# A change to a kernel

A Trainium2 kernel in raw Bass. Each change is traced through the code before it is run; then its result is given, and at the end why.

## The inputs

From the reference program:

~~~python
D_MODEL = 1024
BATCH = 1
SEQ = 512
DEPTH = 1
CHUNK = 64
MIX_WIDTH = D_MODEL
LRU_WIDTH = MIX_WIDTH // 2
ATT_WIDTH = MIX_WIDTH - LRU_WIDTH
LRU_BLOCKS = 8
LRU_BLOCK_W = LRU_WIDTH // LRU_BLOCKS
CONV_W = 4
LRU_C = 8.0
ATT_HEADS = 8
ATT_HEAD_DIM = ATT_WIDTH // ATT_HEADS
Q_BLOCK = 128
D_FF = -(-8 * D_MODEL // (3 * 256)) * 256
IN_COLS = 2 * LRU_WIDTH + 3 * ATT_WIDTH
EPS = 1e-6
GRID_W = 64
HEAD_DIM = 64
NA_HEADS = 8
NA_KH_MAX = 8
NA_KW = 16
NA_QBLK = 16
NA_BAND = 2 * NA_KW
NA_W = NA_HEADS * HEAD_DIM
GQA_HEADS = 8
GQA_KV_HEADS = 2
GQA_QBLK = 128
ROPE_THETA = 10000.0
GQA_Q_W = GQA_HEADS * HEAD_DIM
GQA_KV_W = GQA_KV_HEADS * HEAD_DIM
MEM_TOKENS = 256
MEM_HEADS = 4
MEM_HEAD_DIM = 128
MEM_W = MEM_HEADS * MEM_HEAD_DIM
N_BRANCH = 3
BRANCH_WIDTH = 512
GATE_W = N_BRANCH * D_MODEL
IN_W = 3 * NA_W + GQA_Q_W + 2 * GQA_KV_W + MEM_W + GATE_W
N_EXPERTS = 16
EC_CAPACITY_FACTOR = 2
D_FF_EXPERT = 1024
LN_EPS = 1e-5
RMS_EPS = 1e-6
NEG_INF = -1e30
def setup_inputs(seed=0):
    out = dict(first_inputs(seed))
    for name, value in second_inputs(seed + 1).items():
        if name != "x":
            out[name + "_2"] = value
    return out
def setup_inputs(seed=0):
    import zlib
    import numpy as np
    out = dict(_drawn_inputs(seed))
    spreads = {}
    factors = {'b_rg': 8.0,
     'b_ig': 8.0,
     'b_gate_2': 8.0,
     'na_rpb_2': 28.167,
     'gqa_q_gain_2': 8.0,
     'gqa_k_gain_2': 8.0,
     'ln2_b_2': 2.751}
    for name, (base, spread) in spreads.items():
        noise = np.random.default_rng([zlib.crc32(name.encode()), seed]).standard_normal(out[name].shape)
        drawn = base * np.exp(spread * noise) if base else spread * noise
        out[name] = __import__('jax').numpy.asarray(drawn.astype(out[name].dtype))
    for name, factor in factors.items():
        out[name] = (out[name] * factor).astype(out[name].dtype)
    return out
~~~

## The kernel

This version passes the check below. Parts that the changes do not touch are left out, as marked.

~~~python
from contextlib import ExitStack
import numpy as np
import concourse.bass as bass
from concourse import mybir
P = 128
S = 512
D = 1024
KT = D // P
TT = S // P
UC = 256
DFF = 2816
E = 16
CAP = 64
DFE = 1024
M = 256
QE = 4
RS = 13
EARLY = 2
HALVED = 4
AFTER_LOGITS = 30
IN_X = (22, 26)
ALPHA = 2.0 ** 0.25
NEG = -1e30
# ... lines 24 to 26 left out
ALU = mybir.AluOpType
ACT = mybir.ActivationFunctionType
AX = mybir.AxisListType.X
C_ID, C_LT, C_NEG, C_NAM, C_ONE, C_TC = 0, 128, 256, 384, 480, 608
C_EPS6, C_EPS5, C_COS, C_SIN, C_IOTA = 612, 613, 614, 742, 870
C_N1 = C_IOTA
C_N = C_IOTA + S
V_GMIX, V_GFFN, V_CW, V_CB, V_BRG, V_BIG, V_LAM, V_GLRU, V_GATT, V_BG, V_GQ = 0, 8, 16, 32, 36, 40, 44, 48, 52, 56, 80
V_N = 80 + 128
class Step:
    def __init__(self, kind, counts, after=None, kw=None, dst=None, src=None,
                 u=None, w=None, c0=0, K=KT, mode=None, evac=None, nt=S, row0=0, who=(), r0=0,
                 dh=None, dl=None, nf=0, T=TT, k0=0, cols=UC, scale=None, perm=False, f32=False, const=1.0, n0=0,
                 d=0, grow=None, rows=None,
                 att=None, h=0, half=0, n=0, hs=(), qt=(), nkt=(), a=None):
        self.kind, self.counts, self.after, self.kw, self.dst, self.src = kind, counts, after, kw, dst, src
# ... lines 43 to 51 left out
def number(plan):
    at = {}
    for st in plan:
        st.at = dict(at)
        for s, n in st.counts.items():
            at[s] = at.get(s, 0) + n
        st.end = dict(at)
    return at
def build(nc, x, w_in, w_out, w_ffn_in, w_ffn_out, mem, w_in2, w_memkv, w_branch, w_out2, w_router,
# ... lines 61 to 63 left out
    def at(name, kb, shape, dt=F32):
        return nc.alloc_sbuf_tensor_at(name, shape, dt, offset=base + int(kb * 1024), align_bytes=32)
    def sem(name):
        return ctx.enter_context(nc.semaphore(name))
    XH = at("XH", 0, [P, KT, S], F32R)
    XL = at("XL", 16, [P, KT, S], F32R)
    YSQ = at("YSQ", 24, [P, 4, S])
    X2T = at("X2T", 0, [P, KT, S])
    WH = at("WH", 32, [P, 2, KT * UC], F32R)
    WL = at("WL", 48, [P, 2, KT * UC], F32R)
    AH = at("AH", 64, [P, KT, S], F32R)
    AL = at("AL", 80, [P, KT, S], F32R)
    XN = at("XN", 64, [P, TT, D])
    MH = at("MH", 144.5, [P, KT, M], F32R)
    ML = at("ML", 152.5, [P, KT, M], F32R)
    LX = at("LX", 64, [P, 4, 3 + S])
    LTH = at("LTH", 64, [P, 4, S])
    LG = at("LG", 72.25, [P, 4, S])
    LC = at("LC", 80.5, [P, 4, S])
    LI = at("LI", 88.5, [P, 4, S])
    YL_ = at("YL_", 80.5, [P, 4, S])
    SE = at("SE", 64, [P, 2, 2, S])
    SK = at("SK", 72, [P, 2, 2, S])
    SC = at("SC", 201.5, [P, 2, S + 1])
    MSK = at("MSK", 205.5625, [P, S])
    SQ = at("SQ", 80, [P, P])
    YAL = at("YAL", 88.5, [P, 4, S], F32R)
    YH2 = at("YH2", 64, [P, 4, S], F32R)
    YL2 = at("YL2", 80, [P, 4, S], F32R)
    TMP = at("TMP", 189.5, [P, 4, S])
    VN = at("VN", 72, [P, TT, 512])
    GQT = at("GQT", 88, [P, TT, 512])
    R0 = 96.5
    LR = at("LR", R0 + 40, [P, 4, S])
    MEMT = at("MEMT", R0 + 40, [P, 2, D])
    RAW = at("RAW", R0, [P, 2, KT * UC])
    RING = [at(f"RING{i}", kb, [P, 2048]) for i, kb in enumerate((*(R0 + 8 * i for i in range(8)), 181.5, 189.5, 197.5, 56, 16))]
    ONCE = {n: [at(f"ONCE{n}{h}", kb, [P, 1024]) for h, kb in enumerate(kbs)]
            for n, kbs in ((15, (36, 28)), (34, (48, 52)), (AFTER_LOGITS, (24, 32)), (38, (40, 44)))}
    QT = at("QT", R0 + 16, [P, 4, S])
    KTT = at("KTT", R0 + 24, [P, 4, S])
    VT = at("VT", R0 + 32, [P, TT, 512])
    YAH = at("YAH", R0 + 40, [P, 4, S], F32R)
    FG = at("FG", R0 + 16, [P, 2, S])
    FP = at("FP", R0 + 20, [P, 2, S])
    VB = at("VB", R0 + 32, [P, 4, 2, 512])
    QG = at("QG", R0 + 16, [P, 4, S])
    KG = at("KG", R0 + 24, [P, 2, S])
    QM = at("QM", R0 + 32, [P, 4, S])
    RT = at("RT", R0 + 48, [P, 3, 640])
    GFIN = at("GFIN", R0 + 24, [P, D])
    LN1R = at("LN1R", 8, [P, 2, D])
    RES = at("RES", 64, [P, TT, D])
    LGP = at("LGP", 32, [P, S])
    SEL = at("SEL", 34, [P, E])
    LNC = at("LNC", 180.9375, [P, 2, KT])
    GT = [at(f"GT{i}", kb, [P, 2, 2, S]) for i, kb in enumerate((72, 88, R0 + 40))]
    MG = at("MG", R0 + 48, [P, KT, S])
    X = at("X", 160.5, [P, TT, D])
    ONCE.update({n: [X[:, 2 * i + h, :] for h in range(2)] for i, n in enumerate(IN_X)})
    B48 = at("B48", 160.5, [P, 8, 8, 48])
    CST = at("CST", 176.5, [P, C_N1])
    VEC = at("VEC", 180, [P, V_N])
    ST = at("ST", 181, [P, 128])
    MKT = at("MKT", 181.5, [P, 4, M])
    MV = at("MV", 185.5, [P, 2, 512])
    PB = at("PB", 189.5, [P, 2, 2, S])
    SN = PB[:, :, :, M:]
    PT = at("PT", 197.5, [P, 4, 256])
    KVT = at("KVT", 201.5, [P, TT, 256])
    BD = at("BD", 201.5, [P, 2, 4, P])
    YH3 = at("YH3", 160.5, [P, 4, S], F32R)
    YL3 = at("YL3", 168.5, [P, 4, S], F32R)
    RTOK = at("RTOK", 0, [P, TT, 34], F32R)
    SLOT = at("SLOT", 0.5625, [P, TT, E])
    CHO = at("CHO", 1, [P, 2, TT, E], F32R)
    CSUM = at("CSUM", 1.5, [P, 2, TT, E])
    LTR = at("LTR", 2, [P, P], F32R)
    ONR = at("ONR", 2.5, [P, P], F32R)
    GX = at("GX", 3, [P, 2, 34])
    THR = at("THR", 3.375, [32, 1])
    OHT = at("OHT", 4, [P, TT, QE * CAP], F32R)
    XS = [at(f"XS{i}", kb, [P, KT, QE, CAP]) for i, kb in enumerate((8, 48))]
    SS = at("SS", 24, [P, 2, S], F32R)
    HT = at("HT", 28, [P, 2, KT, P])
    SG = at("SG", 36, [P, DFE])
    YHM = at("YHM", 40, [P, D], F32R)
    YLM = at("YLM", 44, [P, D], F32R)
    YH7 = at("YH7", 8, [P, D], F32R)
    YL7 = at("YL7", 12, [P, D], F32R)
    JUNK = at("JUNK", 48, [P, 4, 512])
    IOTA = at("IOTA", 205.5, [P, S])
    GCOL = at("GCOL", 180.8125, [P, E // 2])
    ICOL = at("ICOL", 180.875, [P, E // 2])
    IDR = at("IDR", 180, [P, P], F32R)
    LN2R = at("LN2R", 0, [P, 2, D])
    AF = at("AF", 12, [32, 256])
    VAL = at("VAL", 14, [32, CAP])
    VSW = at("VSW", 14.25, [32, CAP])
    VMX = at("VMX", 14.5, [32, CAP])
    WR = at("WR", 34.25, [P, KT, 32])
    LGT = at("LGT", 15.5, [P, TT, E])
    X2H = at("X2H", 64, [P, TT, D], F32R)
    X2L = at("X2L", 80, [P, TT, D], F32R)
    ps = [ctx.enter_context(nc.psum_tensor(f"bank{i}", [P, 512], F32)) for i in range(8)]
    LIN, SB, TR, PV = ps[0:3], ps[3:5], ps[5:7], ps[7]
    TXB = [TR[0], TR[1], SB[0], SB[1]]
    ident = CST[:, C_ID:C_ID + P]
    ROWS = CST[0:16, C_LT:C_LT + 256]
# ... lines 173 to 175 left out
    def vec(c, n=1):
        return VEC[:, c:c + n]
    raw_in = [sem(f"raw_in{i}") for i in range(2)]
    names = """w_hi w_lo res evA evD act_hi act_lo tx_ps tx_hi tx_lo ms sd rc nrm conv gmm sig ysm w0_hi w0_lo
               lexp lgl lt lm2 lsq lin lrec ysq yn yhi ylo qk mx e_ab msk p tr ptA ptD pv o rope rxn rope_p
               ms_hi ms_lo saved band0 band1 x2h x2l lgp lgs afp af top ixp rtok cols colg rcp pn ohi t1A t1D wrp xt_ps xtA xtD lgc lg2 sq ass rat lrs asq arc fms fsd fnr ftn fnrm""".split()
    names.extend(["rms_q", "rsd_q"])
    s = {n: sem(n) for n in names}
# ... lines 184 to 186 left out
    xd = nc.dram_tensor("x_saved", (S, D), F32, kind="Internal").ap().rearrange("(t p) d -> p t d", p=P)
    win_rpb = nc.dram_tensor("win_rpb", (16, 120, 48), F32, kind="Internal").ap()
# ... lines 189 to 193 left out
    def wait(e, name, values, less=0):
        v = values.get(name, 0) - less
        if v > 0:
            e.wait_ge(s[name], v)
# ... lines 198 to 201 left out
    def add(kind, counts, **kw):
        st = Step(kind, counts, **kw)
        plan.append(st)
        return st
    def unit(w, c0, K, mode, evac, dst=None, src="x", nt=S, row0=0, k0=0, split=0, **kw):
        nres = {"F": 2, "T": nt // 256, "wide": TT}[mode]
        sh = []
        for r in range(nres):
            if evac == "ffn":
                sh.append("act" if r == 0 else "dve")
            elif evac in ("accX", "mixX", "branch"):
                sh.append("dve")
            elif evac in ("gate", "naq", "scaled"):
                sh.append("act")
            else:
# ... lines 217 to 228 left out
    def rest(st, now=None):
        now = now or range(len(st.now), len(st.who))
        sh = [st.who[r] for r in now]
        more = add("rest", dict(res=len(sh), evA=sh.count("act"), evD=sh.count("dve")), a=st)
        more.now = now
        return more
    def in_two(*args, first=1, **kw):
        made = []
        return [lambda: made.append(unit(*args, split=first, **kw)), lambda: rest(made[0])]
    def in_parts(*args, parts, **kw):
        made = []
        def part(i):
            return lambda: rest(made[0], range(i, i + 1)) if i else made.append(unit(*args, split=1, **kw))
        return [part(i) for i in range(parts)]
    def take_banks(st):
        for r in range(len(st.who)):
            b = (len(results) if not lin_of else lin_of[-1] + 1) % (2 if narrow else 3)
            prev_of.append(max((i for i, c in enumerate(lin_of) if c == b), default=None))
            lin_of.append(b)
            results.append((st, r))
    def tx(src, dh, dl, nf, T, scale=None, perm=False, f32=False, const=1.0, **kw):
        st = add("tx", dict(tx_ps=nf, tx_hi=nf, tx_lo=0 if f32 else nf), src=src, dh=dh, dl=dl, nf=nf,
                 T=T, scale=scale, perm=perm, f32=f32, const=const, n0=len(txs), kw=kw)
        txs.extend([st] * nf)
        return st
    def rms(src, dst, d, grow=None, **kw):
        return add("rms", dict(sd=TT, rc=TT, nrm=TT), src=src, dst=dst, d=d, grow=grow, kw=kw)
    atts = []
    def attention(kind, heads, halves, fill, after):
# ... lines 258 to 274 left out
        def w_step(i):
            add("W", dict(p=2), a=mine[i])
        def x_step(i):
            add("X", dict(p=2), a=mine[i])
        def n_step(i):
            mine[i].norm = add("N", dict(rcp=1, pn=1), a=mine[i])
        def fill_step(i):
            for f in fill.get(i, ()):
                f()
        def t_step(i):
            add("T", dict(tr=1), a=mine[i])
        def c_step(i):
            mine[i].c = add("C", dict(ptA=1, ptD=int(mine[i].nkt[1] > 2)), a=mine[i])
        def o_step(i):
            mine[i].o = add("O", dict(pv=1, o=1, ohi=1, sq=int(kind == "stick")), a=mine[i])
        turn = (((s_step, 0), (w_step, 0), (t_step, 1), (c_step, 1), (o_step, 2), (fill_step, 0)) if kind == "stick" else
                ((s_step, 0), (o_step, 3), (t_step, 2), (c_step, 2), (x_step, 0), (n_step, 1), (fill_step, 0)))
        for i in range(n + max(lag for _, lag in turn)):
            for f, lag in turn:
                if f is fill_step or 0 <= i - lag < n:
                    f(i - lag)
# ... lines 296 to 298 left out
    def memk(j):
        return lambda: unit(w_memkv[0], UC * j, KT, "F", "copy", dst=lambda r: MKT[:, 2 * j + r, :], src="m", nt=M)
    def memv(j):
        return lambda: unit(w_memkv[0], 512 + UC * j, KT, "T", "copy", dst=lambda r: MV[:, :, UC * j:UC * j + UC],
                            src="m", nt=M)
# ... lines 304 to 314 left out
    def lg(j):
        return unit(win, 512 + UC * j, KT, "F", "copy", dst=lambda r: LG[:, 2 * j + r, :])
# ... lines 317 to 322 left out
    def made(args, kw, now):
        return unit(*args, **kw) if now else (args, kw)
    def queries(j, now=True):
        return made((win, 1024 + UC * j, KT, "F", "scaled"), dict(dst=lambda r: QT[:, 2 * j + r, :], scale=0.125), now)
    def keys(j, now=True):
        return made((win, 1536 + UC * j, KT, "F", "copy"), dict(dst=lambda r: KTT[:, 2 * j + r, :]), now)
    def vals(j, now=True):
        return made((win, 2048 + UC * j, KT, "T", "copy"),
                    dict(dst=lambda r: VT[:, 2 * r:2 * r + 2, UC * j:UC * j + UC]), now)
# ... lines 332 to 340 left out
    def norm_sum():
        st = add("lnorm", dict(res=1, evA=1, lrs=1), after=qkv[1], who=["act"], r0=len(results))
        take_banks(st)
    def out_half(j, h, unit=unit, **kw):
        return unit(w_out[0], 512 * j, 4, "wide", "accX", src=("xl", "ya")[h], row0=512 * h, part=h, **kw)
    def halves(part):
        return in_two(*part[0], **part[1])
# ... lines 348 to 359 left out
    rms(X, XN, D, after=plan[-1])
# ... lines 361 to 373 left out
    def naq(j):
        return (win2, UC * j, KT, "F", "naq"), dict(dst=lambda r: QT[:, 2 * j + r, :])
    def nak(j):
        return (win2, 512 + UC * j, KT, "F", "copy"), dict(dst=lambda r: KTT[:, 2 * j + r, :])
    def nav(j):
        return (win2, 1024 + UC * j, KT, "T", "copy"), dict(dst=lambda r: VN[:, 2 * r:2 * r + 2, UC * j:UC * j + UC])
    def gqm(j):
        return (win2, 2304 + UC * j, KT, "F", "scaled"), dict(dst=lambda r: QM[:, 2 * j + r, :], scale=float(P) ** -0.5)
    def gate_home(g, j):
        return MG[:, 2 * j:2 * j + 2, :] if g == 0 else GT[(2 * g + j // 2 - 2) % 3][:, j % 2, :, :]
    def gate(g, j):
        return (win2, 2816 + D * g + UC * j, KT, "F", "gate"), dict(g=g, j=j)
    def branch(g, j):
        return (w_branch[0, g], UC * j, 4, "F", "branch"), dict(src=f"y{g}", g=g, j=j)
    def whole(part):
        args, kw = part
        return unit(*args, **kw)
    def pieces_of(*parts):
        return [f for args, kw in parts for f in in_two(*args, **kw)]
    bands = []
    def na_band():
        bands.append(add("band", {f"band{len(bands) // 4}": 16 * 4}, half=len(bands) // 4, h=len(bands) % 4))
# ... lines 396 to 398 left out
    def rope_tile(t):
        add("rope", dict(rope=1, rxn=1, rope_p=1), half=t, after=kvu)
# ... lines 401 to 430 left out
    def msplit(f0, n):
        add("msplit", dict(ms_hi=n, ms_lo=n), n0=f0, n=n)
# ... lines 433 to 464 left out
    SRC = {"x": (XH, XL), "xl": (XH[:, 0:4], XL[:, 0:4]), "ya": (YAH, YAL), "m": (MH, ML), "a": (AH, AL), "y0": (YH2, YL2), "y1": (YH3, YL3),
           "y2": (YH2, YL2)}
    def bank_free(e, st, n):
        if prev_of[n] is not None:
            evacuated(e, prev_of[n])
        if lin_of[n]:
            wait(e, "e_ab", st.at)
        if lin_of[n] == 2:
            wait(e, "mx", st.at)
            wait(e, "p", st.at)
    class Chain:
        def __init__(self, e, name):
            self.e, self.s, self.n = e, sem(name), 0
        def link(self, ins):
            ins.then_inc(self.s, 1)
            self.n += 1
            self.e.wait_ge(self.s, self.n)
        def sign(self, ins):
            ins.then_inc(self.s, 1)
            self.n += 1
            return self.n
        def need(self, value):
            self.e.wait_ge(self.s, value)
    def pieces(a, b):
        bank = TR[b][:, :].rearrange("p (k q) -> p k q", k=2)
        if a.nkt[0] >= 2 * b + 2:
            return [(PT[:, 2 * b:2 * b + 2, :], bank)]
        return [(PT[:, 2 * b, :], bank[:, 0, :])]
    score_banks, score_prev = [], []
    for a in atts:
        turn = [3, 4, 2]
        for j in range(2):
            b = turn[(2 * a.n + j) % len(turn)]
            score_prev.append(max((i for i, c in enumerate(score_banks) if c == b), default=None))
            score_banks.append(b)
    def score_bank(a, j):
        return ps[score_banks[2 * a.n + j]]
    def evacuated(e, n):
        a, d = res_shares[n]
        if a:
            e.wait_ge(s["evA"], a)
        if d:
            e.wait_ge(s["evD"], d)
# ... lines 508 to 520 left out
    def shaped(st, bank):
        if st.mode == "F":
            return bank[:, :st.nt]
        if st.mode == "wide":
            return bank[:, :]
        return bank[:, :].rearrange("p (t c) -> p t c", t=2)
# ... lines 527 to 539 left out
    def rope_views():
        return (RT[:, 0, :].rearrange("p (h c) -> p h c", h=10),
                RT[:, 1, :].rearrange("p (i h c) -> p i h c", i=2, h=10),
                RT[:, 2, :].rearrange("p (i h c) -> p i h c", i=2, h=10))
    def rotate(engine, link, t, two, i, factors, op):
        xn = rope_views()[0]
        for n, col in enumerate(factors):
            f = CST[:, col + 32 * t:col + 32 * t + 32].unsqueeze(1).to_broadcast([P, 10, 32])
            ins = engine.tensor_tensor(two[:, n], xn[:, :, n::2], f, ALU.mult)
        link(ins)
        q = GQT[:, t, :].rearrange("p (h c) -> p h c", h=8)
        engine.tensor_tensor(q[:, :, i::2], two[:, 0, 0:8], two[:, 1, 0:8], op)
        kk = KVT[:, t, 0:128].rearrange("p (h c) -> p h c", h=2)
        return engine.tensor_tensor(kk[:, :, i::2], two[:, 0, 8:10], two[:, 1, 8:10], op)
    def tokens_first(st, f, bank, dst):
        t, g = divmod(f, 2)
        return bank.rearrange("p (f c) -> p f c", c=P), dst[:, 4 * g:4 * g + 4, t * P:t * P + P]
    QUADS = E // QE
    ring_in = [sem(f"ring_in{i}") for i in range(RS)]
    once_in = {n: sem(f"once_in{n}") for n in ONCE}
    used_half = sem("used_half")
    row1_ps, spread1, row_ps, spread, resid, whole = (sem(n) for n in "row1_ps spread1 row_ps spread resid whole".split())
    (used, oht, ssr, gth, xsc, su, hm, tp, hc, yh, yl, sct, acc) = (
        sem(n) for n in "used oht ssr gth xsc su hm tp hc yh yl sct acc".split())
    GU = [LIN[0], LIN[1], LIN[2], PV]
    YB = [[LIN[2], PV] if g % 2 else SB for g in range(E // 2)]
    FB = [LIN[0:2], [LIN[2], PV], TR, SB]
    gu_v = w_gu[0].rearrange("e (k p) f -> p (e k) f", p=P)
    dn_v = w_down[0].rearrange("e (i p k) d -> p (e i) (k d)", k=2, p=P)
    todo = [(kind, 2 * q + i) for q in range(QUADS) for kind in "GD" for i in range(2)]
    order = [(kind, g, c) for kind, g in todo for c in range(16 if kind == "G" else 8)]
    chunks = len(order)
    done_at = {(kind, g): n + 1 for n, (kind, g, c) in enumerate(order)}
    ringed = [n for n in range(chunks) if n not in ONCE]
    place_of = {n: r for r, n in enumerate(ringed)}
    def ring_place(n):
        return place_of.get(n)
    def weight(n, f):
        r = ring_place(n)
        return ONCE[n][f // 1024][:, f % 1024:f % 1024 + 512] if r is None else RING[r % RS][:, f:f + 512]
    LAST = E // 2 - 1
    FIN = (0, 2, 3, 1)
    last_in = [sem(f"last_in{h}") for h in range(2)]
    row_half, fsc, fct = sem("row_half"), sem("fsc"), sem("fct")
    def scattered_last(t, h):
        return 7 + h if t == FIN[-1] else 3 * h + FIN.index(t) + 1
    def experts_sp(sp):
        def source(n):
            kind, g, c = order[n]
            if kind == "G":
                return gu_v[:, 8 * (2 * g + c % 2) + c // 2, :]
            return dn_v[:, (2 * g + c % 2) * 4 + c // 2, :]
        def load(n):
            src, r = source(n), ring_place(n)
            if r is not None:
                sp.dma_start(RING[r % RS][:, :], src).then_inc(ring_in[r % RS], 16)
                return
            for h in range(2):
                if n == AFTER_LOGITS and h:
                    sp.wait_ge(s["lg2"], 1)
                sp.dma_start(ONCE[n][h][:, :], src[:, 1024 * h:1024 * h + 1024]).then_inc(once_in[n], 16)
        wait(sp, "pv", total)
        for r in (2, 3, 4, 8, 9, 10):
            load(ringed[r])
        wait(sp, "ms_hi", total)
        wait(sp, "ms_lo", total)
        for r in (5, 6, 7):
            load(ringed[r])
        wait(sp, "w_lo", total)
        for r in (0, 1):
            load(ringed[r])
        wait(sp, "res", total)
        for n in (*ringed[RS - 2:RS], 15, 34, 38, AFTER_LOGITS):
            load(n)
        sp.wait_ge(s["x2l"], TT)
        sp.wait_ge(s["xt_ps"], KT)
        for n in IN_X:
            load(n)
        def slot_free(n):
            sp.wait_ge(used, ringed[ring_place(n) - RS] + 1)
        for n in range(0, HALVED, 2):
            for h in range(2):
                sp.wait_ge(*((used, n + 2) if h else (used_half, n // 2 + 1)))
                for r in (RS + n, RS + n + 1):
                    src, c = source(ringed[r]), slice(1024 * h, 1024 * h + 1024)
                    sp.dma_start(RING[r % RS][:, c], src[:, c]).then_inc(ring_in[r % RS], 16)
        for n in ringed[RS + HALVED:-2]:
            slot_free(n)
            load(n)
        for h in range(2):
            for n in (chunks - 2, chunks - 1):
                if h == 0:
                    slot_free(n)
                src = dn_v[:, (2 * LAST + n % 2) * 4 + 3, :].rearrange("p (k d) -> p k d", k=2)
                slot = RING[ring_place(n) % RS][:, :].rearrange("p (k d) -> p k d", k=2)
                c = slice(512 * h, 512 * h + 512)
                sp.dma_start(slot[:, :, c], src[:, :, c]).then_inc(last_in[h], 16)
        both, left, right = slice(0, D), slice(0, 512), slice(512, D)
        for done, n, t, c in ((s["fnr"], 1, 0, both), (s["fnr"], 2, 3, both), (s["fnr"], 3, 2, left),
                              (s["fnrm"], 1, 1, left), (s["fnrm"], 2, 1, right), (s["fnr"], 4, 2, right)):
            sp.wait_ge(done, n)
            sp.dma_start(out[0].rearrange("(t p) d -> t p d", p=P)[t][:, c], X[:, t, c]).then_inc(out_in, 16)
        sp.wait_ge(out_in, 16 * 6)
    def experts_pool(pool, link):
# ... lines 644 to 653 left out
        for t in range(TT):
            nc.gpsimd.tensor_tensor(RES[:, t, :], RES[:, t, :], LN1R[:, 1, :], ALU.add).then_inc(resid, 1)
        for i, t in enumerate(FIN):
            pool.wait_ge(s["x2h"], TT + i + 1)
            nc.gpsimd.tensor_tensor(X2L[:, t, :], X[:, t, :], X2H[:, t, :].bitcast(F32),
# ... lines 659 to 665 left out
    def experts_act(act, chain):
        A = nc.scalar.activation
# ... lines 668 to 692 left out
        def outputs(g):
            act.wait_ge(s["colg"], g // 2 + 1)
            if g and g < LAST:
                act.wait_ge(sct, 8 * g)
            dst = YH7 if g == LAST else YHM
            for h in range(2):
                if g == LAST:
                    act.wait_ge(row_half, h + 1)
                A(dst[:, 512 * h:512 * h + 512], YB[g][h][:, :], ACT.Copy, scale=GCOL[:, g:g + 1]).then_inc(yh, 1)
        def residual_rows(q):
            act.wait_ge(row1_ps, q + 1)
            A(LN1R[:, q // 2, 512 * (q % 2):512 * (q % 2) + 512], LIN[q % 2][:, :], ACT.Copy,
              scale=ALPHA).then_inc(spread1, 1)
        def rows_spread(q):
            act.wait_ge(row_ps, q + 1)
            A(LN2R[:, q // 2, 512 * (q % 2):512 * (q % 2) + 512], TR[1][:, :], ACT.Copy).then_inc(spread, 1)
        def tokens(p, batches):
            for d in (2 * j + i for j in batches for i in range(2)):
                act.wait_ge(gth, KT * p + d + 1)
                bank = SB[d % 2][:, 0:QE * CAP]
                A(XS[p % 2][:, d, :, :], bank.rearrange("p (e c) -> p e c", e=QE), ACT.Identity,
                  scale=LNC[:, 0, d:d + 1], bias=LNC[:, 1, d:d + 1]).then_inc(xsc, 1)
        def gated(g):
            act.wait_ge(used, done_at["G", g])
            if g:
                act.wait_ge(tp, 2 * g)
            for h in range(2):
                A(SG[:, 512 * h:512 * h + 512], GU[h][:, :], ACT.Silu).then_inc(su, 1)
        def hidden(g):
            for i in range(2):
                act.wait_ge(tp, 2 * g + i + 1)
                A(HT[:, g % 2, 4 * i:4 * i + 4, :], TR[i][:, :].rearrange("p (f s) -> p f s", s=P),
                  ACT.Copy).then_inc(hc, 1)
        tokens(0, range(4))
        for kind, g in todo:
            if kind == "D":
                if g == 1:
                    tokens(1, range(1))
                if g == LAST - 3:
                    for q in range(4):
                        residual_rows(q)
                if g == LAST:
                    act.preload_act_table_set("sqrt_and_others")
                else:
                    act.wait_ge(used, done_at["D", g])
                outputs(g)
                continue
            if g == 2:
                tokens(1, range(1, 4))
            if g % 2 and 1 < g < LAST:
                tokens(g // 2 + 1, range(4))
            if g == LAST:
                A(IDR[:, :], ident, ACT.Copy)
                for t in FIN:
                    act.wait_ge(whole, t + 1)
                    A(X2H[:, t, :], X[:, t, :], ACT.Copy).then_inc(s["x2h"], 1)
                for q in range(4):
                    rows_spread(q)
            gated(g)
            hidden(g)
        def root(t):
            act.wait_ge(s["fms"], (0, 3, 1).index(t) + 1)
            A(ST[:, 4 + t:5 + t], ST[:, 97 + 2 * t:98 + 2 * t], ACT.Sqrt,
              bias=CST[:, C_EPS5:C_EPS5 + 1]).then_inc(s["fsd"], 1)
        def scaled(t, turn):
            act.wait_ge(fct, turn)
            A(X[:, t, :], X[:, t, :], ACT.Copy, scale=ST[:, 8 + t:9 + t]).then_inc(s["ftn"], 1)
        mean, part, square = ST[:, 100:101], ST[:, 72:74], ST[:, 74:77]
        for h in range(2):
            act.wait_ge(fsc, scattered_last(2, h))
            ins = A(JUNK[:, h, :], FB[2][h][:, :], ACT.Identity, scale=1.0 / D, accum_out=part[:, h:h + 1])
        chain.link(ins)
        chain.link(A(mean, part[:, 0:1], ACT.Identity, bias=part[:, 1:2]))
        root(0)
        for h in range(2):
            ins = A(JUNK[:, 2 + h, :], FB[2][h][:, :], ACT.Square, scale=-1.0, bias=mean, accum_out=square[:, h:h + 1])
        chain.link(ins)
        chain.link(A(square[:, 2:3], square[:, 0:1], ACT.Identity, bias=square[:, 1:2]))
        A(ST[:, 6:7], square[:, 2:3], ACT.Sqrt, scale=1.0 / D, bias=CST[:, C_EPS5:C_EPS5 + 1]).then_inc(s["fsd"], 1)
        scaled(0, 1)
        root(3)
        scaled(3, 2)
        scaled(2, 3)
        root(1)
    def experts_dve(dve, chain):
        V, link = nc.vector, chain.link
        for k in range(1, KT, 2):
            dve.wait_ge(s["xt_ps"], k + 1)
            V.tensor_scalar(X2T[:, k, :], TX8[k][:, :], LNC[:, 0, k:k + 1], LNC[:, 1, k:k + 1], ALU.mult,
                            ALU.add).then_inc(s["xtD"], 1)
        dve.wait_ge(s["lg2"], 1)
        lg = LIN[0][:, 0:TT * E].rearrange("p (t e) -> p t e", e=E)
        link(V.tensor_reduce(ST[:, 0:4], lg, AX, ALU.max))
        V.tensor_tensor(LGT[:, :, :], lg, ST[:, 0:4].unsqueeze(2).to_broadcast([P, TT, E]),
                        ALU.subtract).then_inc(s["lgs"], 1)
        dve.wait_ge(s["afp"], 1)
        link(V.tensor_reduce(ST[:, 4:8], LGT[:, :, :], AX, ALU.add))
        link(V.reciprocal(ST[:, 8:12], ST[:, 4:8]))
        V.tensor_tensor(LGT[:, :, :], LGT[:, :, :], ST[:, 8:12].unsqueeze(2).to_broadcast([P, TT, E]),
                        ALU.mult).then_inc(s["af"], 1)
        dve.wait_ge(s["ixp"], 1)
        found = SB[0][0:32, 0:256]
        for i in range(CAP // 8):
            r = slice(8 * i, 8 * i + 8)
            link(V.max(VAL[:, r], found))
            if i < CAP // 8 - 1:
                link(V.match_replace(AF[:, :], VAL[:, r], found, -1.0))
                found = AF[:, :]
        link(V.stream_shuffle(VSW[:, :], VAL[:, :], [(i + E) % 32 for i in range(32)]))
        link(V.tensor_tensor(VMX[:, :], VAL[:, :], VSW[:, ::-1], ALU.max))
        V.tensor_reduce(THR[:, :], VMX[:, :], AX, ALU.min).then_inc(s["top"], 1)
        dve.wait_ge(s["rtok"], 1)
        V.tensor_tensor(RTOK[:, :, 1 + E:1 + 2 * E], LGT[:, :, :], RTOK[:, :, 1:1 + E].bitcast(F32),
                        ALU.subtract).then_inc(s["rtok"], 1)
        dve.wait_ge(s["ixp"], 2)
        least = LIN[1][:, 0:E].unsqueeze(1).to_broadcast([P, TT, E])
        V.tensor_tensor(CHO[:, 0], LGT[:, :, :], least, ALU.is_gt)
        V.tensor_tensor(CHO[:, 1], LGT[:, :, :], least, ALU.is_equal).then_inc(s["top"], 1)
        dve.wait_ge(s["ixp"], 3)
# ... lines 812 to 815 left out
        def one_hot_tokens(p):
            for u in range(0, TT, 2):
                V.tensor_tensor(OHT[:, u:u + 2, :].rearrange("p t (e c) -> p t e c", c=CAP),
                                SLOT[:, u:u + 2, QE * p:QE * p + QE].unsqueeze(3).to_broadcast([P, 2, QE, CAP]),
                                IOTA[:, 1:1 + CAP].unsqueeze(1).unsqueeze(1).to_broadcast([P, 2, QE, CAP]),
                                ALU.is_equal).then_inc(oht, 1)
        def slot_columns(p):
            dve.wait_ge(s["cols"], p + 1)
            link(V.tensor_copy(GX[:, :, :], TR[1][:, 0:68].rearrange("p (j c) -> p j c", j=2)))
            V.tensor_copy(ICOL[:, 2 * p:2 * p + 2], GX[:, :, 0])
            for e in range(2):
                half = slice(CAP * e, CAP * e + CAP)
                gx = GX[half, :, :].rearrange("p j c -> p (j c)")
                c = 1 + QE * p + e
                ins = V.tensor_tensor(GCOL[half, 2 * p:2 * p + 2], gx[:, c:c + 37:36], gx[:, c + E:c + E + 37:36],
                                      ALU.add)
            ins.then_inc(s["colg"], 1)
            dve.wait_ge(s["colg"], p + 1)
        one_hot_tokens(0)
        slot_columns(0)
        def outputs(g):
            hi, lo = (YH7, YL7) if g == LAST else (YHM, YLM)
            for h in range(2):
                dve.wait_ge(yh, 2 * g + h + 1)
                c = slice(512 * h, 512 * h + 512)
                V.scalar_tensor_tensor(lo[:, c], YB[g][h][:, :], GCOL[:, g:g + 1],
                                       hi[:, c].bitcast(F32), ALU.mult, ALU.subtract).then_inc(yl, 1)
        def accumulate(g, k):
            dve.wait_ge(sct, 8 * g + k + 1)
            xs = X[:, k // 2, 512 * (k % 2):512 * (k % 2) + 512]
            if g == 0:
                V.tensor_copy(xs, TR[k % 2][:, :]).then_inc(acc, 1)
            else:
                V.tensor_tensor(xs, TR[k % 2][:, :], xs, ALU.add).then_inc(acc, 1)
        def gated(g):
            for h in range(2):
                dve.wait_ge(su, 2 * g + h + 1)
                sg = SG[:, 512 * h:512 * h + 512]
                V.tensor_tensor(sg, GU[2 + h][:, :], sg, ALU.mult).then_inc(hm, 1)
        def slots_of(g):
            V.tensor_scalar(SS[:, g % 2, :], IOTA[:, :], ICOL[:, g:g + 1], None, ALU.is_equal).then_inc(ssr, 1)
        for idx, (kind, x) in enumerate(todo):
            if kind == "G":
                if x == 2:
                    slot_columns(1)
                gated(x)
                if x % 2 and 1 < x < LAST:
                    slot_columns(x // 2 + 1)
                if x % 2 == 0 and x < LAST - 1:
                    dve.wait_ge(gth, KT * (x // 2 + 1))
                    one_hot_tokens(x // 2 + 1)
            else:
                outputs(x)
                if x < LAST - 1:
                    for k in range(2 * TT):
                        accumulate(x, k)
                if x == LAST - 2:
                    dve.wait_ge(acc, 8 * x + 8)
                    for t in range(TT):
                        dve.wait_ge(resid, t + 1)
                        V.tensor_tensor(X[:, t, :], X[:, t, :], RES[:, t, :], ALU.add).then_inc(whole, 1)
            if idx + 1 < len(todo) and todo[idx + 1][0] == "D":
                slots_of(todo[idx + 1][1])
        def moments(t):
            for h in range(2):
                dve.wait_ge(fsc, scattered_last(t, h))
                ins = V.bn_stats(ST[:, 48 + 12 * t + 6 * h:54 + 12 * t + 6 * h], FB[t][h][:, :])
            link(ins)
            V.bn_aggr(ST[:, 96 + 2 * t:98 + 2 * t],
                      ST[:, 48 + 12 * t:60 + 12 * t].rearrange("p (i c) -> p i c", i=2)).then_inc(s["fms"], 1)
            dve.wait_ge(s["fms"], (0, 3, 1).index(t) + 1)
        def centred(t, turn):
            for h in range(2):
                c = slice(512 * h, 512 * h + 512)
                dst = FB[t][h][:, :] if t == FIN[-1] else X[:, t, c]
                ins = V.scalar_tensor_tensor(dst, FB[t][h][:, :], ST[:, 96 + 2 * t:97 + 2 * t], LN2R[:, 0, c],
                                             ALU.subtract, ALU.mult)
            link(ins)
            dve.wait_ge(s["fsd"], turn)
            return V.reciprocal(ST[:, 8 + t:9 + t], ST[:, 4 + t:5 + t])
        dve.wait_ge(spread, 4)
        moments(0)
        centred(0, 1).then_inc(fct, 1)
        moments(3)
        centred(3, 3).then_inc(fct, 1)
        centred(2, 2).then_inc(fct, 1)
        moments(1)
        link(centred(1, 4))
        for h in range(2):
            c = slice(512 * h, 512 * h + 512)
            V.scalar_tensor_tensor(X[:, 1, c], FB[1][h][:, :], ST[:, 9:10], LN2R[:, 1, c],
                                   ALU.mult, ALU.add).then_inc(s["fnrm"], 1)
    def experts_pe(pe):
        T = nc.tensor
        for name in ("o", "p", "ptA", "ptD", "tx_hi", "tx_lo"):
            wait(pe, name, total)
        def transposed(k, t):
            return T.transpose(TX8[k][:, t * P:t * P + P], X[:, t, k * P:k * P + P], ident)
        def features_made(k):
            pe.wait_ge(s["xtD" if k % 2 else "xtA"], k // 2 + 1)
        for t in range(TT - 1):
            pe.wait_ge(s["t1A"], t + 1)
            for k in range(4):
                transposed(k, t)
        for name in ("evA", "evD"):
            wait(pe, name, total)
        for k in range(4, KT - 1):
            for t in range(TT - 1):
                transposed(k, t)
        pe.wait_ge(s["t1D"], 1)
        for k in range(KT - 1):
            transposed(k, TT - 1).then_inc(s["xt_ps"], 1)
        features_made(0)
        for t in range(TT):
            ins = transposed(KT - 1, t)
        ins.then_inc(s["xt_ps"], 1)
        pe.wait_ge(s["wrp"], 1)
        for k in range(KT):
            features_made(k)
            g = slice(32 * (k % 4), 32 * (k % 4) + 32)
            ins = T.matmul(PV[g, :], WR[:, k, :], X2T[:, k, :], start=k < 4, stop=k >= 4)
        ins.then_inc(s["lgp"], 1)
        pe.wait_ge(s["lgc"], 1)
        for t in range(TT):
            ins = T.matmul(LIN[0][:, E * t:E * t + E], LGP[:, t * P:t * P + P], SEL[:, :], start=True, stop=True)
        ins.then_inc(s["lg2"], 1)
# ... lines 942 to 980 left out
        def columns(p, scattered):
            if scattered:
                pe.wait_ge(acc, scattered)
            for j in range(2):
                for t in range(TT):
                    ins = T.matmul(TR[1][:, 34 * j:34 * j + 34], OHT[:, t, P * j:P * j + P], RTOK[:, t, :],
                                   start=t == 0, stop=t == TT - 1)
            ins.then_inc(s["cols"], 1)
        def scatter(g, k):
            t, c = slice(k // 2 * P, k // 2 * P + P), slice(512 * (k % 2), 512 * (k % 2) + 512)
            if k == 0:
                pe.wait_ge(yh, 2 * g + 2)
                pe.wait_ge(yl, 2 * g + 2)
                pe.wait_ge(ssr, g + 1)
            if k == 1:
                pe.wait_ge(s["colg"], min(g // 2 + 2, QUADS) if g > 1 else 1)
            if k >= 2:
                pe.wait_ge(acc, 8 * g + k - 1)
            T.matmul(TR[k % 2][:, :], SS[:, g % 2, t], YHM[:, c], start=True, stop=False)
            T.matmul(TR[k % 2][:, :], SS[:, g % 2, t], YLM[:, c], start=False, stop=True).then_inc(sct, 1)
        def residual(t):
            pe.wait_ge(s["x2h"], TT + FIN.index(t) + 1)
            pe.wait_ge(s["x2l"], TT + FIN.index(t) + 1)
            for h in range(2):
                c = slice(512 * h, 512 * h + 512)
                T.matmul(FB[t][h][:, :], IDR[:, :], X2H[:, t, c], start=True, stop=False)
                T.matmul(FB[t][h][:, :], IDR[:, :], X2L[:, t, c], start=False, stop=False)
        def late_scatter(g, t, halves=(0, 1)):
            hi, lo = (YH7, YL7) if g == LAST else (YHM, YLM)
            for h in halves:
                c = slice(512 * h, 512 * h + 512)
                T.matmul(FB[t][h][:, :], SS[:, g % 2, t * P:t * P + P], hi[:, c], start=False, stop=False)
                ins = T.matmul(FB[t][h][:, :], SS[:, g % 2, t * P:t * P + P], lo[:, c], start=False, stop=g == LAST)
                if g == LAST:
                    ins.then_inc(fsc, 1)
        def hidden(g, scattered):
            pe.wait_ge(hm, 2 * g + 2)
            if scattered:
                pe.wait_ge(acc, scattered)
            for f in range(KT):
                c = slice(f // 2 * 2 * P + f % 2, f // 2 * 2 * P + 2 * P, 2)
                ins = T.transpose(TR[f // 4][:, f % 4 * P:f % 4 * P + P], SG[:, c], ident)
                if f % 4 == 3:
                    ins.then_inc(tp, 1)
        def spread_row(bank, first, landed):
            for h in range(2):
                r = first + h
                ins = T.matmul(bank[:, 256 * h:256 * h + 256], ident[0:16, r:r + 1].to_broadcast([16, P]), ROWS[:, :],
                               start=True, stop=True)
            ins.then_inc(landed, 1)
        def landed(n):
            r = ring_place(n)
            if r is None:
                pe.wait_ge(once_in[n], 32)
            elif n < chunks - 2:
                pe.wait_ge(ring_in[r % RS], 16 * (r // RS + 1 + (r >= RS and r % RS < HALVED)))
# ... lines 1037 to 1081 left out
        for n, (kind, x, c) in enumerate(order):
# ... lines 1083 to 1096 left out
            if c % 2:
# ... lines 1098 to 1104 left out
                    pe.wait_ge(hc, 2 * x + 4)
                    columns(x // 2 + 1, 8 * scattered)
                if (kind, x) == ("D", LAST - 3) and c in (1, 5):
                    for h in range(2):
                        if c == 1:
                            pe.wait_ge(rows2_in, 16)
                            pe.wait_ge(su, 2 * LAST - 2)
                        else:
                            pe.wait_ge(spread1, h + 1)
                        spread_row(LIN[h], 4 * (c // 4) + 2 * h, row1_ps)
                if (kind, x) == ("G", LAST) and c > 8:
                    q = c // 2 - 4
                    if q:
                        pe.wait_ge(spread, q)
                    else:
                        pe.wait_ge(acc, 8 * scattered)
                        pe.wait_ge(hc, 2 * LAST)
                    spread_row(TR[1], 8 + 2 * q, row_ps)
                if prev and prev[0] == "D" and prev[1] < LAST - 1 and c < 7:
                    if c == 1:
                        pe.wait_ge(hc, 4 * (prev[1] // 2 + 1))
                    for k in ((0, 1, 2), (3, 4, 5), (6, 7))[c // 2]:
                        scatter(prev[1], k)
                    scattered = prev[1] + 1
                if (kind, x) == ("D", LAST - 1):
                    if c == 1:
                        pe.wait_ge(su, E)
                        residual(0)
                    if c == 5:
                        pe.wait_ge(hc, E)
                        pe.wait_ge(spread, 4)
                        residual(2)
                if (kind, x) == ("D", LAST):
                    if c == 1:
                        pe.wait_ge(ssr, LAST)
                        pe.wait_ge(yh, 2 * LAST)
                        pe.wait_ge(yl, 2 * LAST)
                        late_scatter(LAST - 1, 0)
                    if c == 3:
                        residual(3)
                        late_scatter(LAST - 1, 2)
        late_scatter(LAST - 1, 3)
        pe.wait_ge(ssr, E // 2)
        for h in range(2):
            pe.wait_ge(yh, E - 1 + h)
            pe.wait_ge(yl, E - 1 + h)
            for t in FIN[:-1]:
                late_scatter(LAST, t, (h,))
        residual(FIN[-1])
        late_scatter(LAST - 1, FIN[-1])
        late_scatter(LAST, FIN[-1])
    block = ctx.enter_context(nc.Block())
    xv = x[0].rearrange("(t p) d -> t p d", p=P)
    @block.sync
    def _(sp):
        for t in range(TT):
            sp.dma_start(X[:, t, :], xv[t]).then_inc(x_in[t], 16)
        for st in plan:
            if st.kind == "unit":
                u, K = st.u, st.K
                if u >= 2:
                    sp.wait_ge(s["w_lo"], u - 1)
                if u == 1:
                    sp.wait_ge(raw_in[0], 32)
                dst = RAW[:, u % 2, :K * st.cols].rearrange("p (k c) -> p k c", c=st.cols)
                if st.evac == "ffn":
                    for g in range(2):
                        src = st.w[:, g * DFF + st.c0:g * DFF + st.c0 + P].rearrange("(k p) c -> p k c", p=P)
                        sp.dma_start(dst[:, :, g * P:g * P + P], src).then_inc(raw_in[u % 2], 16)
                else:
                    src = st.w[st.row0:st.row0 + K * P, st.c0:st.c0 + st.cols].rearrange("(k p) c -> p k c", p=P)
                    for h in range(2):
                        kk = slice(h * K // 2, (h + 1) * K // 2)
                        sp.dma_start(dst[:, kk, :], src[:, kk, :]).then_inc(raw_in[u % 2], 16)
                if u == 1:
                    sp.dma_start(MEMT[:, :, :], mem[0].rearrange("(t p) d -> p t d", p=P)).then_inc(mem_in, 16)
                    for a, b in ((C_LT, C_ONE), (C_COS, C_N1)):
                        sp.dma_start(CST[:, a:b], consts[:, a:b]).then_inc(late_in, 16)
            elif st is router:
                experts_sp(sp)
    @block.gpsimd
    def _(pool):
        pool_chain = Chain(pool, "pool_chain")
        pool.memset(BD[:, :, :, :], 0.0).then_inc(bd0, 1)
        pool.wait_ge(bd0, 1)
        pool.wait_ge(raw_in[0], 32)
# ... lines 1191 to 1253 left out
    def _(act):
        chain = Chain(act, "act_chain")
        link = chain.link
        A = nc.scalar.activation
# ... lines 1258 to 1263 left out
        def split_hi(u):
            if u >= len(units) or u in begun:
                return
            begun.add(u)
            n = units[u].K * units[u].cols
            act.wait_ge(raw_in[u % 2], 32 * (u // 2 + 1))
            if u >= 2:
                act.wait_ge(s["res"], units[u - 1].r0)
            if u == 0:
                A(WH[:, 0, :n // 2], RAW[:, 0, :n // 2], ACT.Copy).then_inc(s["w0_hi"], 1)
                return
            A(WH[:, u % 2, :n], RAW[:, u % 2, :n], ACT.Copy).then_inc(s["w_hi"], 1)
        def evacuate(st, now):
# ... lines 1277 to 1282 left out
            for r in now.now:
# ... lines 1284 to 1298 left out
                elif st.evac == "naq":
                    ins = A(st.dst(r).rearrange("p (b c r) -> p r b c", b=4, c=16),
                            bank[:, :].rearrange("p (r b c) -> p r b c", r=8, b=4), ACT.Copy, scale=0.125)
                elif st.evac == "scaled":
                    ins = A(st.dst(r), bank[:, :], ACT.Copy, scale=st.kw["scale"])
                else:
                    ins = A(st.dst(r), shaped(st, bank), ACT.Copy)
                ins.then_inc(s["evA"], 1)
        def pre_scores(a):
            n = a.n
            if n == 0:
                act.wait_ge(s["lrec"], 1)
            for j in range(2):
                nk = a.nkt[j] * P
                if n >= 2:
                    act.wait_ge(s["p"], 2 * n + j - 3)
                act.wait_ge(s["qk"], 2 * n + j + 1)
                A(SK[:, n % 2, j, :nk], score_bank(a, j)[:, :nk], ACT.Sigmoid, scale=-1.0)
                A(SE[:, n % 2, j, :nk], score_bank(a, j)[:, :nk], ACT.Sigmoid).then_inc(s["e_ab"], 1)
        def exponentials(a):
            n = a.n
            if n >= 2:
                act.wait_ge(s["tr"], n - 1)
                wait(act, "rcp", a.at, 1)
            for j in range(2):
                nk = a.nkt[j] * P
                act.wait_ge(s["mx"], a.at.get("mx", 0) + j + 1)
                c = 2 * (n % 2) + j
                src = SN[:, n % 2, j, :] if a.att == "na" else score_bank(a, j)[:, :nk]
                A(PB[:, n % 2, j, :nk], src, ACT.Exp, bias=ST[:, 16 + c:17 + c],
                  accum_out=ST[:, 20 + c:21 + c]).then_inc(s["p"], 1)
# ... lines 1330 to 1456 left out
    def _(dve):
        chain = Chain(dve, "dve_chain")
        link = chain.link
        V = nc.vector
# ... lines 1461 to 1522 left out
        def deviation(t):
            dve.wait_ge(s["sd"], ln1.at.get("sd", 0) + t + 1)
            link(V.reciprocal(ST[:, 8 + t:9 + t], ST[:, 4 + t:5 + t]))
            V.tensor_scalar(ST[:, 12 + t:13 + t], ST[:, 96 + 2 * t:97 + 2 * t], ST[:, 8 + t:9 + t], -1.0,
                            ALU.mult, ALU.mult).then_inc(s["rc"], 1)
# ... lines 1528 to 1574 left out
        def output(a):
            n = a.n
            src, hi, lo = features(a)
            dve.wait_ge(s["ohi"], a.o.end["ohi"])
            if a.att == "stick":
                V.scalar_tensor_tensor(lo, src, vec(V_GATT + a.h), hi.bitcast(F32), ALU.mult,
                                       ALU.subtract).then_inc(s["o"], 1)
                return
            V.tensor_tensor(lo, src, hi.bitcast(F32), ALU.subtract).then_inc(s["o"], 1)
        def reciprocals(st):
            n = st.a.n
            c = 2 * (n % 2)
            dve.wait_ge(s["p"], 2 * n + 2)
            wait(dve, "pn", st.at, 1)
            V.reciprocal(ST[:, 24 + c:26 + c], ST[:, 20 + c:22 + c]).then_inc(s["rcp"], 1)
        def rope(st):
            H = 10
# ... lines 1592 to 1758 left out
    def _(pe):
        T = nc.tensor
        pe.wait_ge(consts_in, 32)
        def product(st, now):
# ... lines 1763 to 1774 left out
            if st.evac == "branch":
                wait(pe, "o", y_done[st.kw["g"]].end)
            i0 = plan.index(st)
            fresh = plan[i0 - 1] if i0 else None
            by_tiles = fresh is txx and st.mode == "T"
# ... lines 1780 to 1794 left out
            def tile_there(k):
                if step_by and k not in waited and k >= step_by[2]:
                    waited.add(k)
                    pe.wait_ge(step_by[0], step_by[1] + k - step_by[2])
# ... lines 1799 to 1832 left out
        def banks_idle(st):
            for name in ("ptA", "ptD", "tx_hi", "tx_lo", "sig"):
                wait(pe, name, st.at)
# ... lines 1836 to 1848 left out
        def scores(a, j):
            q, kk = qk(a, j)
            o = score_bank(a, j)[:, 0:a.nkt[j] * P]
            if a.att == "na":
                o = o.rearrange("p (r c) -> p r c", r=8)
            score_bank_free(pe, a, j)
            T.matmul(o, q, kk, start=True, stop=True).then_inc(s["qk"], 1)
        def square_sum(a):
            c = 256 + 4 * a.h + a.qt[0]
            pe.wait_ge(s["sq"], a.n + 1)
            return T.matmul(PV[:, c:c + 1], SQ[:, :], ones[:, 0:1], start=True, stop=True)
        def values(a, j, kt):
            h = a.hs[j]
            if a.att == "stick":
                return VT[:, kt, 64 * h:64 * h + 64]
            if a.att == "na":
                return VB[:, a.qt[j], kt, 64 * h:64 * h + 64]
            if a.att == "gqa":
                return KVT[:, kt, 128 + 64 * (h // 4):192 + 64 * (h // 4)]
            return MV[:, kt, P * h:P * h + P]
# ... lines 1869 to 1994 left out
def kernel(**inputs):
# ... lines 1996 to 1998 left out
    def cols(v):
        return v.reshape(-1, P).T
    conv = a["conv_w"][0].reshape(4, 4, P).transpose(2, 1, 0).reshape(P, 16)
    vecs = np.concatenate(
        [cols(a["norm_mix"]), cols(a["norm_ffn"]), conv, cols(a["conv_b"]), cols(a["b_rg"]), cols(a["b_ig"]),
         cols(a["lru_lambda"]), cols(a["norm_lru_out"]), cols(a["norm_att_out"]), cols(a["b_gate_2"]),
         np.tile(a["gqa_q_gain_2"], (P, 1)), np.tile(a["gqa_k_gain_2"], (P, 1))], axis=1)
# ... lines 2006 to 2014 left out
    args = {k: nc.dram_tensor(k, v.shape, F32, kind="ExternalInput").ap() for k, v in arrays.items()}
    args["out"] = nc.dram_tensor("out", (1, S, D), F32, kind="ExternalOutput").ap()
# ... lines 2017 to 2019 left out
~~~

## The check

Each version is built for the chip and then run in the instruction-level simulator with its race detector on. The run must end, and the outputs must be finite and agree with the reference within bounds. A version can fail by a data race, a semaphore race, a deadlock, NaN or inf, wrong values, a read of memory that it has not written, or a refusal by the build. The simulator fills memory that was never written with NaN and refuses most reads of bytes that still belong to an earlier tile. The race detector takes semaphore waits and drains, with what follows from them, as order. Queue order serves between TensorE's matmuls and transposes, except in the row-tile case below; on another engine it does not order a compute instruction's write after an earlier compute instruction's read, whatever the distance. It also counts as data races, when nothing orders them, two engines on one PSUM bank and 32-partition quadrant, reads included; two matmuls from different row tiles of one tiling mode into one bank and quadrant; and two Pool instructions in which different Q7 cores both read or both write the same 16 partitions, the cores being counted from each operand's start partition. A wait on an engine's compute instruction covers its earlier compute instructions. Most reads of SBUF or PSUM bytes last written under another tensor's name are refused, padding included.

## Change 1, to the kernel above

~~~diff
--- before.py
+++ after.py
@@ -578,11 +578,11 @@
         r = ring_place(n)
         return ONCE[n][f // 1024][:, f % 1024:f % 1024 + 512] if r is None else RING[r % RS][:, f:f + 512]
     LAST = E // 2 - 1
-    FIN = (0, 2, 3, 1)
+    FIN = (0, 3, 2, 1)
     last_in = [sem(f"last_in{h}") for h in range(2)]
     row_half, fsc, fct = sem("row_half"), sem("fsc"), sem("fct")
     def scattered_last(t, h):
-        return 7 + h if t == FIN[-1] else 3 * h + FIN.index(t) + 1
+        return 2 * FIN.index(t) + h + 1
     def experts_sp(sp):
         def source(n):
             kind, g, c = order[n]
@@ -758,19 +758,19 @@
             act.wait_ge(fct, turn)
             A(X[:, t, :], X[:, t, :], ACT.Copy, scale=ST[:, 8 + t:9 + t]).then_inc(s["ftn"], 1)
         mean, part, square = ST[:, 100:101], ST[:, 72:74], ST[:, 74:77]
+        root(0)
+        scaled(0, 1)
         for h in range(2):
             act.wait_ge(fsc, scattered_last(2, h))
             ins = A(JUNK[:, h, :], FB[2][h][:, :], ACT.Identity, scale=1.0 / D, accum_out=part[:, h:h + 1])
         chain.link(ins)
         chain.link(A(mean, part[:, 0:1], ACT.Identity, bias=part[:, 1:2]))
-        root(0)
+        root(3)
         for h in range(2):
             ins = A(JUNK[:, 2 + h, :], FB[2][h][:, :], ACT.Square, scale=-1.0, bias=mean, accum_out=square[:, h:h + 1])
         chain.link(ins)
         chain.link(A(square[:, 2:3], square[:, 0:1], ACT.Identity, bias=square[:, 1:2]))
         A(ST[:, 6:7], square[:, 2:3], ACT.Sqrt, scale=1.0 / D, bias=CST[:, C_EPS5:C_EPS5 + 1]).then_inc(s["fsd"], 1)
-        scaled(0, 1)
-        root(3)
         scaled(3, 2)
         scaled(2, 3)
         root(1)
@@ -891,15 +891,18 @@
                 ins = V.scalar_tensor_tensor(dst, FB[t][h][:, :], ST[:, 96 + 2 * t:97 + 2 * t], LN2R[:, 0, c],
                                              ALU.subtract, ALU.mult)
             link(ins)
+            return inverse(t, turn) if turn else None
+        def inverse(t, turn):
             dve.wait_ge(s["fsd"], turn)
             return V.reciprocal(ST[:, 8 + t:9 + t], ST[:, 4 + t:5 + t])
         dve.wait_ge(spread, 4)
         moments(0)
         centred(0, 1).then_inc(fct, 1)
         moments(3)
-        centred(3, 3).then_inc(fct, 1)
-        centred(2, 2).then_inc(fct, 1)
+        centred(3, 2).then_inc(fct, 1)
+        centred(2, None)
         moments(1)
+        inverse(2, 3).then_inc(fct, 1)
         link(centred(1, 4))
         for h in range(2):
             c = slice(512 * h, 512 * h + 512)
@@ -1140,16 +1143,20 @@
                         pe.wait_ge(yh, 2 * LAST)
                         pe.wait_ge(yl, 2 * LAST)
                         late_scatter(LAST - 1, 0)
-                    if c == 3:
-                        residual(3)
-                        late_scatter(LAST - 1, 2)
-        late_scatter(LAST - 1, 3)
         pe.wait_ge(ssr, E // 2)
-        for h in range(2):
+        def last_scatter(t, h):
             pe.wait_ge(yh, E - 1 + h)
             pe.wait_ge(yl, E - 1 + h)
-            for t in FIN[:-1]:
-                late_scatter(LAST, t, (h,))
+            late_scatter(LAST, t, (h,))
+        residual(3)
+        last_scatter(0, 0)
+        late_scatter(LAST - 1, 3)
+        last_scatter(0, 1)
+        for h in range(2):
+            last_scatter(3, h)
+        late_scatter(LAST - 1, 2)
+        for h in range(2):
+            last_scatter(2, h)
         residual(FIN[-1])
         late_scatter(LAST - 1, FIN[-1])
         late_scatter(LAST, FIN[-1])
~~~

### Trace

1. The hunks, in order.
- `FIN` goes from (0, 2, 3, 1) to (0, 3, 2, 1). It touches the order of the X2H and X2L splits and the counts on `x2h`, `x2l`, `whole`.
- `scattered_last` becomes `2 * FIN.index(t) + h + 1`: the waits on `fsc`.
- ScalarE tail: `root(0)` and `scaled(0, 1)` move to the front, `root(3)` moves ahead of the Square pass. This touches `fms`, `fsd`, `fct`, `ftn`, ST columns and FB[2].
- VectorE tail: `centred` is split, `centred(2, None)` runs without the `fsd` wait, and `inverse(2, 3)` follows `moments(1)`. This touches FB[2], `ST[:, 100:101]`, `fsd`, `fct`.
- TensorE tail: `residual(3)` and `late_scatter(LAST - 1, 2)` leave the loop, and the last scatters go tile by tile. This touches FB[0], FB[3], FB[2], FB[1], `fsc`, `yh`, `yl`.

2. Banks. `FB = [LIN[0:2], [LIN[2], PV], TR, SB]` gives FB[0] = banks 0 and 1, FB[1] = banks 2 and 7, FB[2] = banks 5 and 6, FB[3] = banks 3 and 4. LAST is 7. YB[6] is SB and YB[7] is banks 2 and 7.

3. Do the `fsc` counts match? Only `g == LAST` increments `fsc`. The new TensorE order gives (0,0) = 1, (0,1) = 2, (3,0) = 3, (3,1) = 4, (2,0) = 5, (2,1) = 6, (1,0) = 7, (1,1) = 8. The formula with the new FIN gives 1 and 2 for tile 0, 3 and 4 for tile 3, 5 and 6 for tile 2, 7 and 8 for tile 1. The two lists agree. The Trainium skill, "PSUM — Partial Sum Buffer", states that matmuls start and complete in program order, so each count names one matmul.

4. Does each accumulation group still open with `start=True` and close last? `residual(0)` and `residual(2)` stay in D of LAST - 1. Tile 3 runs `residual(3)`, then the LAST - 1 scatter, then the LAST scatter. Tile 2 gets LAST - 1 before LAST. `residual(3)` overwrites banks 3 and 4, which held YB[6]; `pe.wait_ge(yh, 14)` and `pe.wait_ge(yl, 14)` at `c == 1` of D LAST come earlier on the same queue and cover both readers. `residual(1)` overwrites YB[7] after `last_scatter` has waited for `yh` and `yl` at 16. The sums are complete and in order.

5. Does the new FIN keep the split counts? ScalarE writes X2H in the order 0, 3, 2, 1, each behind `whole` at t + 1. Pool follows with `x2h` at 5, 6, 7, 8 in the same order. `residual(2)` now needs 7 on both semaphores, `residual(3)` needs 6. These copies sit at G LAST on ScalarE, ahead of `gated(7)`, and depend only on `whole`, so TensorE gets them. The increment of `x2l` and the Pool code for `ftn` and `fnr` are partly left out and are not judged.

6. The `fsd` sequence. ScalarE now increments it in the order `root(0)` = 1, `root(3)` = 2, tile 2's Sqrt = 3, `root(1)` = 4. VectorE waits with `centred(0, 1)`, `centred(3, 2)`, `inverse(2, 3)`, `centred(1, 4)`. Each value names the right producer. `fct` rises in the order tile 0, 3, 2, matching `scaled(0, 1)`, `scaled(3, 2)`, `scaled(2, 3)`. `ftn` keeps the order 0, 3, 2.

7. Can the tail lock? VectorE: `moments(0)` needs `fsc` 2 and gives `fms` 1; ScalarE `root(0)` gives `fsd` 1; `centred(0, 1)` gives `fct` 1; `scaled(0, 1)` runs. ScalarE then needs `fsc` 5 and 6, which TensorE gives with no wait on this tail, since `outputs(7)` on both engines comes earlier. `moments(3)` gives `fms` 2, `root(3)` gives `fsd` 2, `centred(3, 2)` gives `fct` 2. ScalarE reaches `fsd` 3 with chain waits only. `moments(1)` gives `fms` 3 after `fsc` 8, `inverse(2, 3)` gives `fct` 3, and `root(1)` gives `fsd` 4. Every wait has a producer that can run, so there is no cycle.

8. Who writes what `centred(2, None)` reads? Its instruction is `V.scalar_tensor_tensor(dst, FB[t][h][:, :], ST[:, 96 + 2 * t:97 + 2 * t], ...)` with t = 2: banks 5 and 6 and `ST[:, 100:101]`. That column is `mean`, written by ScalarE in `chain.link(A(mean, part[:, 0:1], ACT.Identity, bias=part[:, 1:2]))`. The last VectorE wait before it is `dve.wait_ge(s["fsd"], 2)` in `centred(3, 2)`. Count 2 is `root(3)`, which ScalarE issues after the linked write of `mean`, and that write follows `act.wait_ge(fsc, 6)`. So the matmuls into banks 5 and 6, the Identity pass and `mean` are all ordered before the VectorE read. The values read are the finished ones.

9. Is the Square pass also ordered against it? ScalarE issues, directly after `root(3)`:
`A(JUNK[:, 2 + h, :], FB[2][h][:, :], ACT.Square, scale=-1.0, bias=mean, accum_out=square[:, h:h + 1])`
for h = 0 and 1. These read banks 5 and 6 on all 128 partitions, with no wait on VectorE before them. In the passing version VectorE ran `centred(3, 3)` first, and count 3 was `root(3)`, issued after the Square pass and tile 2's Sqrt, so `centred(2, 2)` read FB[2] only when ScalarE had left it. Now VectorE holds only `fsd` 2 when `centred(2, None)` starts, and the wait for 3 has moved into `inverse(2, 3)`, after `moments(1)`. Between the wait for 2 and the read stands one `reciprocal`, with no further wait.

10. The other direction gives no order either. ScalarE's last wait on VectorE before the Square pass is `fms` 2 in `root(3)`, incremented in `moments(3)`, two calls before `centred(2, None)`. Both engines are released by the same event, `root(3)`: ScalarE goes on to bank 5 and then bank 6, and VectorE, after the reciprocal, does the same. The Trainium skill, "PSUM — Partial Sum Buffer", reports that a ScalarE read and a VectorE read on one bank and quadrant collide, raise an error and return wrong data. The check counts that pair as a data race. Nothing orders these four reads on any schedule.

11. Remaining places. `scaled(0, 1)` reads X tile 0 behind `fct` 1, which follows the linked writes of `centred(0)`. `scaled(2, 3)` is behind `fct` 3, incremented after the linked writes to X tile 2. `inverse(2, 3)` reads `ST[:, 6:7]` behind `fsd` 3. VectorE reads banks 0 and 1 while TensorE writes banks 3 to 6, and reads banks 3 and 4 after `fsc` 3 and 4, each bank after its last matmul. No new tensor, shape or operand kind appears.

12. Weighing. The counts on `fsc`, `fsd`, `fct`, `x2h` agree, the build has nothing new to refuse, and no wait cycle exists. One fault is shown by the printed lines and holds on every schedule: ScalarE's Square pass and VectorE's `centred(2, None)` read PSUM banks 5 and 6 with no semaphore between them. The forecast is that the race detector reports this bank conflict as a data race near the end of the run.

Verdict before the run: it fails with a data race (chance of passing: 4 in 100).

### Result

The version failed with a data race.

~~~text
PsumBankConflict: PSUM bank conflict (core 0): DVE READ(bank5) and the earlier Activation READ(bank5) both use PSUM bank 5, partitions 0-31, and nothing orders them: the earlier instruction is Activation instruction #691 and engine DVE is only synchronized with Activation instructions through #690.
Prior Instruction I-2781 : ACT Activation out=[dt.float32@JUNK_153_set+1024:[[2048, 128], [1, 512]], dt.float32@ST_126_set+74:[[128, 128], [1, 1]]] in=[dt.float32@bank5_set:[[512, 128], [1, 512]], dt.float32@ST_126_set+100:[[128, 128], [1, 1]], -1, 0] func=ActivationFunctionType.Square 
Current Instruction I-5082 : DVE TensorScalarPtr out=[dt.float32@X_122_set+2048:[[4096, 128], [1, 512]]] in=[dt.float32@bank5_set:[[512, 128], [1, 512]], dt.float32@ST_126_set+100:[[128, 128], [1, 1]], dt.float32@LN2R_158_set:[[2048, 128], [1, 512]]] op0=AluOpType.subtract reverse0=False op1=AluOpType.mult reverse1=False apply_transpose=False is_tensor_scalar_addr=False is_scalar_tensor_tensor=True is_tensor_tensor_scan=False negate_second_output=False 
~~~

## Trying a fix

Step 9 found this: Activation #691 is the Square pass's first read of bank 5, and VectorE is synchronized only through #690, `root(3)`. The repair can hold `centred(2, None)` until both Square reads finish; `fsd` 3 follows their chain link, and ScalarE reaches it without VectorE's later work.

~~~diff
--- before.py
+++ after.py
@@ -901,4 +901,5 @@
         moments(3)
         centred(3, 2).then_inc(fct, 1)
+        dve.wait_ge(s["fsd"], 3)
         centred(2, None)
         moments(1)
~~~

Count 3 on `fsd` is tile 2's Sqrt, issued after the chain wait on both Square reads, so banks 5 and 6 are left before VectorE reads them. After `root(3)` ScalarE reaches it with chain waits alone, so no cycle arises; the later wait in `inverse(2, 3)` is merely repeated. The remaining risk is a second fault in the reordered tail or in left-out Pool lines, which the printed orders make unlikely. Chance of passing: 91 in 100.

The patched version passed the check.

The run confirms that the wait on `fsd` 3 closes the fault in the simulator; the patched version was not run on a chip. It cures, with slightly more order than the banks need: tile 2's Sqrt is awaited too, and `moments(1)` queues behind that wait. The overlap of `centred(2, None)` with the Square pass is given up. A VectorE wait on the second Square alone should also serve; that was not run.

## Why change 1 failed

The rule comes from the message and from the Trainium skill, "PSUM — Partial Sum Buffer": two engines may not use one bank and quadrant unordered, reads included. Before the change `centred(3, 3)` waited for `root(3)`, then issued after the Square pass, so `centred(2, 2)` was protected. On a chip, overlapping reads raise `PSUM_COLLISION` and mostly return wrong data, by that page; not run.

The trace in hindsight. Steps 8 to 10 hold and decided it: the finished `mean` was ordered, the Square pass was not. The message names bank 5 alone; the printed lines show the same pair on bank 6. Step 5 left the `x2l` increment and the Pool code for `ftn` and `fnr` open as left out. The patched version keeps the new `FIN`, `scattered_last` and TensorE order, which settles those doubts and the counts of steps 3, 4 and 6 for the simulator.

To carry over. When increments of a counting semaphore are reordered or a wait is moved later, list again which instruction each waited value names, and check that any two accesses by different engines to one PSUM bank and 32-partition quadrant, reads included, are still ordered by semaphore waits, directly or through other waits. A wait on the writer alone does not order two readers.
